# A change to a kernel

A Trainium2 kernel in Tile. Each change is traced through the code before it is run; then its result is given, and at the end why.

## The inputs

From the reference program:

~~~python
D_MODEL = 1024
BATCH = 1
SEQ = 2048
DEPTH = 1
GRID_W = 64
CTX_LEN = 256
HG_DIM = 128
HG_WIDTH = D_MODEL // 2
HG_HEADS = HG_WIDTH // HG_DIM
MLP_WIDTH = D_MODEL - HG_WIDTH
MLP_HEADS = 4
MLP_DIM = MLP_WIDTH // MLP_HEADS
MLP_CHUNK = 128
SCAN_CHUNK = 32
MIX_WIDTH = HG_WIDTH + MLP_WIDTH
PROJ_WIDTH = 5 * HG_WIDTH + 2 * MLP_WIDTH
D_FF = 2816
CONV_W = 3
EPS = 1e-6
kernel_name = "hybrid_hgrn2_gmlp_dit_prefix"
_drawn_inputs = setup_inputs
def setup_inputs(seed: int = 0) -> dict:
    key = jax.random.key(seed)
    ks = jax.random.split(key, 22)
    nrm = jax.random.normal
    L, D, F = DEPTH, D_MODEL, D_FF
    return {
        "x": nrm(ks[0], (BATCH, SEQ, D), jnp.float32),
        "c": nrm(ks[1], (BATCH, D), jnp.float32),
        "ctx": nrm(ks[2], (BATCH, CTX_LEN, D), jnp.float32),
        "c_ctx": nrm(ks[3], (D,), jnp.float32),
        "w_ada": nrm(ks[4], (L, D, 6 * D), jnp.float32) * (0.5 * D ** -0.5),
        "b_ada": nrm(ks[5], (L, 6 * D), jnp.float32) * 0.02,
        "norm_mix": 1.0 + 0.1 * nrm(ks[6], (L, D), jnp.float32),
        "norm_ffn": 1.0 + 0.1 * nrm(ks[7], (L, D), jnp.float32),
        "w_in": nrm(ks[8], (L, D, PROJ_WIDTH), jnp.float32) * D ** -0.5,
        "lb_logits_fwd": nrm(ks[9], (L, HG_WIDTH), jnp.float32),
        "lb_logits_bwd": nrm(ks[10], (L, HG_WIDTH), jnp.float32),
        "hg_norm": 1.0 + 0.1 * nrm(ks[11], (L, HG_WIDTH), jnp.float32),
        "sgu_norm_g": 1.0 + 0.1 * nrm(ks[12], (L, MLP_WIDTH), jnp.float32),
        "sgu_norm_b": 0.02 * nrm(ks[13], (L, MLP_WIDTH), jnp.float32),
        "w_spatial": nrm(ks[14], (L, MLP_HEADS, MLP_CHUNK, MLP_CHUNK), jnp.float32) * MLP_CHUNK ** -0.5,
        "b_spatial": 1.0 + 0.1 * nrm(ks[15], (L, MLP_HEADS, MLP_CHUNK), jnp.float32),
        "w_out": nrm(ks[16], (L, MIX_WIDTH, D), jnp.float32) * MIX_WIDTH ** -0.5,
        "w_up": nrm(ks[17], (L, D, 2 * F), jnp.float32) * D ** -0.5,
        "conv_w": nrm(ks[18], (L, CONV_W, CONV_W, F), jnp.float32) / CONV_W,
        "conv_b": 0.02 * nrm(ks[19], (L, F), jnp.float32),
        "w_down": nrm(ks[20], (L, F, D), jnp.float32) * F ** -0.5,
        "norm_final": 1.0 + 0.1 * nrm(ks[21], (D,), jnp.float32),
    }
def setup_inputs(seed=0):
    import zlib
    import numpy as np
    out = dict(_drawn_inputs(seed))
    spreads = {}
    factors = {'ctx': 200.0,
     'c_ctx': 123.725,
     'hg_norm': 3.737,
     'sgu_norm_g': 3.804,
     'sgu_norm_b': 25.181,
     'b_spatial': 3.641,
     'conv_b': 8.0}
    for name, (base, spread) in spreads.items():
        noise = np.random.default_rng([zlib.crc32(name.encode()), seed]).standard_normal(out[name].shape)
        drawn = base * np.exp(spread * noise) if base else spread * noise
        out[name] = __import__('jax').numpy.asarray(drawn.astype(out[name].dtype))
    for name, factor in factors.items():
        out[name] = (out[name] * factor).astype(out[name].dtype)
    return out
~~~

## The kernel

This version passes the check below. Parts that the changes do not touch are left out, as marked.

~~~python
from contextlib import ExitStack
import numpy as np
import concourse.bass as bass
from concourse import mybir
from concourse.masks import make_identity
from concourse._compat import with_exitstack
F32 = mybir.dt.float32
F32R = mybir.dt.float32r
BF16 = mybir.dt.bfloat16
U8 = mybir.dt.uint8
AF = mybir.ActivationFunctionType
ALU = mybir.AluOpType
PSUM = bass.MemoryType.PSUM
DRAM = bass.MemoryType.DRAM
P = 128
D = 1024
NK = D // P
SEQ = 2048
TH = SEQ // 2
NCH = TH // P
CTX = 256
HW = 512
NH = 4
FF = 2816
NF = FF // P
GW = 64
RH = TH // GW
EPS = 1e-6
LV = [1, 2, 4, 8, 16, 32, 64]
AL = 512
def level_masks():
    i = np.arange(P)
    m = []
    for b in LV:
        same = (i[:, None] // (2 * b)) == (i[None, :] // (2 * b))
        opp = (i[:, None] // b) != (i[None, :] // b)
        m.append(same & opp)
    m.append(np.eye(P, dtype=bool))
    return np.ascontiguousarray(np.stack(m, 1).reshape(P, 8 * P).astype(np.float32))
def view(t, off, dims):
    return bass.AP(t.tensor, t.offset + off, [list(t.ap[0])] + [list(d) for d in dims])
class Tensor:
    def __init__(self, engine):
        self.engine, self.t = engine, 0.0
    def matmul(self, out, lhsT, rhs, **kw):
        n = 1
        for _, count in rhs.ap[1:]:
            n *= count
        self.t += n / 2400 + 0.0135 if rhs.dtype == F32R else 2 * max(0.112, n / 1200 + 0.005)
        return self.engine.matmul(out, lhsT, rhs, **kw)
    def transpose(self, out, in_, identity):
        self.t += 0.109
        return self.engine.transpose(out, in_, identity)
@with_exitstack
def tile_trunk(ctx, tc, x, c, cx, c_ctx, w_ada, b_ada, norm_mix, norm_ffn, w_in, hg_norm, sgu_g, sgu_b,
               w_sp, b_sp, w_out, w_up, conv_w, conv_b, w_down, norm_final, masks, out):
    nc = tc.nc
    V, S, G, T = nc.vector, nc.scalar, nc.gpsimd, Tensor(nc.tensor)
    ld = nc.sync.dma_start
    st = nc.sync.dma_start
    pin = tc.keep_in_program_order
    x = x[0]
    w_ada, w_in, w_out, w_up, w_down = w_ada[0], w_in[0], w_out[0], w_up[0], w_down[0]
    cst = ctx.enter_context(tc.tile_pool(name="cst", bufs=1))
    dr = ctx.enter_context(tc.tile_pool(name="dr", bufs=1, space=DRAM))
    ident = cst.tile([P, P], F32, name="ident")
    make_identity(nc, ident)
    ones = cst.tile([P, P], F32, name="ones")
    G.memset(ones, 1.0)
    vec = cst.tile([P, 50], F32, name="vec")
    taps = cst.tile([P, 9 * NF], F32, name="taps")
    mhalf = cst.tile([P, 8], F32, name="mhalf")
    G.memset(mhalf, -0.5)
    nmix, nffn, hgn, sgg, sgb, cvb = (vec[:, 0:8], vec[:, 8:16], vec[:, 16:20], vec[:, 20:24], vec[:, 24:28], vec[:, 28:50])
    a1 = cst.tile([P, 2, 8], F32, name="a1")
    s1 = cst.tile([P, 2, 8], F32, name="s1")
    a2 = cst.tile([P, 8], F32, name="a2")
    s2 = cst.tile([P, 8], F32, name="s2")
    cs2 = cst.tile([P, 8, 2], F32, name="cs2")
    g_d = dr.tile([2, D], F32, name="g_d")
    oT_d = [dr.tile([P, NK, TH], F32, name=f"oT{hh}") for hh in range(2)]
    xh_d = dr.tile([P, NK, TH], F32, name="xh_d")
    xl_d = dr.tile([P, NK, TH], F32, name="xl_d")
    wo_d = dr.tile([P, NK, 2, D], F32, name="wo_d")
    xn_d = [dr.tile([P, D], F32, name=f"xn{i}") for i in range(2 * NCH)]
    def rstd(pool, ss, n, scale, bias=EPS):
        r = pool.tile([P, 8], F32, tag="rs", name="rs")
        G.tensor_scalar(out=r[:, :n], in0=ss, scalar1=scale, scalar2=bias, op0=ALU.mult, op1=ALU.add)
        r2 = pool.tile([P, 8], F32, tag="rs2", name="rs2")
        G.tensor_tensor(out=r2[:, :n], in0=r[:, :n], in1=mhalf[:, :n], op=ALU.pow)
        return r2
    def split(hi, lo, raw, eng=None, keep=lambda i: i):
        keep(S.copy(hi, raw))
        (eng or G).tensor_sub(lo, raw, hi.bitcast(F32))
    def mm3(ps, lhi, llo, rhi, rlo, first, last):
        T.matmul(ps, lhi, rhi, start=first, stop=False)
        T.matmul(ps, lhi, rlo, start=False, stop=False)
        T.matmul(ps, llo, rhi, start=False, stop=last)
    class Pump:
        def __init__(self):
            self.tasks, self.soon, self.at = [], [], 0.0
        def add(self, g):
            self.tasks.append(g)
        def later(self, fn, wait):
            self.soon.append((T.t + wait, fn))
        def step(self):
            while self.tasks:
                try:
                    wait = next(self.tasks[0])
                except StopIteration:
                    self.tasks.pop(0)
                    continue
                self.at = T.t + wait
                return
        def slot(self):
            due = [fn for at, fn in self.soon if at <= T.t]
            self.soon = [e for e in self.soon if e[0] > T.t]
            for fn in due:
                fn()
            if self.tasks and T.t >= self.at:
                self.step()
        def drain(self):
            while self.tasks:
                self.step()
        def flush(self):
            while self.soon:
                todo, self.soon = self.soon, []
                for _, fn in todo:
                    fn()
    hg_q, bg_q = Pump(), Pump()
    def slot():
        hg_q.slot()
        bg_q.slot()
    es1, esh, esk, esw = ExitStack(), ExitStack(), ExitStack(), ExitStack()
    with es1:
        ps = es1.enter_context(tc.tile_pool(name="ps1", bufs=1, space=PSUM, reuse_waits="tile"))
        p1 = es1.enter_context(tc.tile_pool(name="p1", bufs=1, reuse_waits="tile"))
        pm = es1.enter_context(tc.tile_pool(name="pm", bufs=1, reuse_waits="tile"))
        pk = esk.enter_context(tc.tile_pool(name="pk", bufs=1, side="right", reuse_waits="tile"))
        ph = esh.enter_context(tc.tile_pool(name="ph", bufs=1, side="right", reuse_waits="tile"))
        wa = [p1.tile([P, NK, TH], F32, tag=t, name="wa", align_bytes=AL) for t in ("xl", "xh")]
        wsT = pm.tile([P, NH, P], F32, name="wsT")
        rh = pm.tile([P, NH, P], F32, name="rh")
        msk = pm.tile([P, 8, P], U8, name="msk")
        hf = [pm.tile([P, P], F32, name=f"hf{h}") for h in range(NH)]
        hb = [pm.tile([P, P], F32, name=f"hb{h}") for h in range(NH)]
        tb0 = [pm.tile([P, NCH], F32, name=f"tb0_{h}") for h in range(NH)]
        def bank(tag):
            return ps.tile([P, 512], F32, tag=tag, name=tag, bufs={"pj": 3, "sc": 2, "mi": 3}[tag])
        def raw_tile():
            return p1.tile([P, D], F32, tag="raw", name="raw", bufs=3)
        w_n, w_raw, w_free = [0], {}, [0, 1]
        def load_raw(key):
            raw = raw_tile().rearrange("p (k c) -> p k c", c=P)
            ld(raw, w_in[:, key[0]:key[0] + P].rearrange("(k p) c -> p k c", p=P))
            w_raw[key] = raw
        def split_w(key):
            if key not in w_raw:
                load_raw(key)
            raw, at = w_raw.pop(key), w_free.pop(0)
            hi = p1.tile([P, NK, P], F32R, tag=f"whi{at}", name="whi", align_bytes=AL)
            lo = p1.tile([P, NK, P], F32R, tag=f"wlo{at}", name="wlo", align_bytes=AL)
            w_n[0] += 1
            split(hi, lo, raw, V if w_n[0] < 8 or w_n[0] < 20 and w_n[0] % 2 else G)
            return hi, lo, at
        def x_sums():
            return pm.tile([P, 8], F32, tag="xss", name="xss", bufs=2)
        def x_square(xs, ss, i0=0):
            for i, xt in enumerate(xs):
                jk = pm.tile([P, D], BF16, tag="acc", name="xjk")
                S.activation(jk, xt, AF.Square, accum_out=ss[:, i0 + i:i0 + i + 1])
        def x_scale(xs, ss):
            r = rstd(pm, ss[:, :len(xs)], len(xs), 1.0 / D)
            for i, xt in enumerate(xs):
                V.tensor_scalar(out=xt, in0=xt, scalar1=r[:, i:i + 1], scalar2=None, op0=ALU.mult)
        def x_mod(pt, which, k, hi, lo, n, eng):
            fl = pm.tile([P, 512], F32, tag="sig", name="xfl", bufs=2)
            V.tensor_scalar(out=fl[:, :n], in0=pt, scalar1=a1[:, which, k:k + 1], scalar2=s1[:, which, k:k + 1],
                            op0=ALU.mult, op1=ALU.add)
            split(hi, lo, fl[:, :n], eng)
        def rows_of(src, t0, n):
            return [src[(t0 + i) * P:(t0 + i + 1) * P, :] for i in range(n)]
        cc = pm.tile([P, 2, 8], F32, name="cc")
        ld(cc[:, 0, :], c[0].rearrange("(p k) -> p k", k=8))
        ld(cc[:, 1, :], c_ctx.rearrange("(p k) -> p k", k=8))
        sg = pm.tile([P, 2, 8], F32, name="sg")
        S.activation(sg, cc, AF.Sigmoid)
        V.tensor_mul(cs2.rearrange("p k w -> p w k"), cc, sg)
        wv = w_ada.rearrange("(p k) e -> p k e", k=8)
        wts, rows = {}, {}
        pct = [bank("mi"), bank("mi"), bank("mi"), bank("sc")]
        xc = [raw_tile() for i in range(2)]
        acc = ph.tile([P, 2, 512], F32, tag="S", name="acc")
        G.memset(acc, 0.0)
        def load_ada(g, n):
            for q in range(2):
                t = wa[n // 2][:, 4 * (n % 2) + 2 * q:4 * (n % 2) + 2 * q + 2, :]
                wts[g, q] = t.rearrange("p a (b e) -> p (a b) e", e=512)
                ld(wts[g, q], wv[:, 4 * q:4 * q + 4, g * 512:(g + 1) * 512])
        def load_bias(g, tag):
            rows[g] = pm.tile([2, 512], F32, tag=tag, name="rows", bufs=2 if tag == "ot" else 1)
            ld(rows[g], b_ada[0:1, g * 512:(g + 1) * 512].broadcast_to([2, 512]))
        def ada_rows(g):
            pa = bank("pj")
            for k in range(8):
                T.matmul(pa[:2, :], cs2[:, k, :], wts[g, k // 4][:, k % 4, :], start=(k == 0), stop=(k == 7))
            V.tensor_add(rows[g], rows[g], pa[:2, :])
            pv = bank("pj")
            for j in range(4):
                T.transpose(pv[:, 2 * j:2 * j + 2], rows[g][:, j * P:(j + 1) * P], ident[:2, :2])
            put_ada(g, [pv[:, w:8:2] for w in range(2)])
        def put_ada(g, cols):
            sl = slice(4 * (g % 2), 4 * (g % 2) + 4)
            for w in range(2):
                if g < 2:
                    V.tensor_copy(s1[:, w, sl], cols[w])
                else:
                    V.scalar_tensor_tensor(out=a1[:, w, sl], in0=cols[w], scalar=1.0, in1=nmix[:, sl],
                                           op0=ALU.add, op1=ALU.mult)
        chl = pk.tile([P, NK, CTX], F32R, tag="F", name="ch", align_bytes=AL)
        cll = ph.tile([P, NK, CTX], F32R, tag="Q", name="cl", align_bytes=AL)
        def ctx_mod(k):
            x_mod(pct[k // 2][:, (k % 2) * 256:(k % 2) * 256 + 256], 1, k, chl[:, k, :], cll[:, k, :], CTX,
                  V if k % 2 else G)
        load_ada(2, 0)
        for i in range(2):
            ld(xc[i], cx[0][i * P:(i + 1) * P, :])
        load_bias(2, "ot")
        for w in range(2):
            ld(acc[0:1, w, :], b_ada[0:1, 0:512])
        load_ada(0, 1)
        vr = pm.tile([50, P], F32, tag="gu", name="vr", bufs=2)
        for a, n, r0 in ((norm_mix[0], 8, 0), (norm_ffn[0], 8, 8), (hg_norm[0], 4, 16), (sgu_g[0], 4, 20),
                         (sgu_b[0], 4, 24), (conv_b[0], 22, 28)):
            ld(vr[r0:r0 + n, :], a.rearrange("(r p) -> r p", p=P))
        load_ada(1, 2)
        load_bias(1, "ot")
        load_raw((0, CTX))
        load_ada(3, 3)
        load_bias(3, "acc")
        nxt = {}
        pv = bank("sc")
        T.transpose(pv[:, :50], vr, ident[:50, :50])
        V.tensor_copy(vec, pv[:, :50])
        ada_rows(2)
        ss = x_sums()
        x_square(xc, ss)
        x_scale(xc, ss)
        for k in range(NK):
            for i in range(2):
                o = (k % 2) * 256 + i * P
                T.transpose(pct[k // 2][:, o:o + P], xc[i][:, k * P:(k + 1) * P], ident)
        for k in range(8):
            for w in range(2):
                V.scalar_tensor_tensor(out=acc[:, w, :], in0=wts[0, k // 4][:, k % 4, :], scalar=cs2[:, k, w:w + 1],
                                       in1=acc[:, w, :], op0=ALU.mult, op1=ALU.add)
        nxt[0, CTX] = split_w((0, CTX))
        load_raw((HW, CTX))
        load_raw((2 * HW, CTX))
        xg = [ph.tile([P, D], F32, tag=t, name="xg", bufs=2) for t in ("vt", "vt", "sgt", "sgt")]
        x_rows = [x[i * P:(i + 1) * P, :] for i in range(2 * NCH)]
        for i in range(4):
            ld(xg[i], x_rows[i])
        ada_rows(1)
        pz = bank("pj")
        for w in range(2):
            for j in range(4):
                o = 2 * (4 * w + j)
                T.matmul(pz[:, o:o + 2], acc[:, w, j * P:(j + 1) * P], ones[:, :2], start=True, stop=True)
        put_ada(0, [pz[:, 8 * w:8 * w + 8:2] for w in range(2)])
        for k in range(4):
            ctx_mod(k)
        nxt[HW, CTX] = split_w((HW, CTX))
        ada_rows(3)
        for k in range(4, NK):
            ctx_mod(k)
        xl = p1.tile([P, NK, TH], F32R, tag="xl", name="xl", align_bytes=AL)
        xh = p1.tile([P, NK, TH], F32R, tag="xh", name="xh", align_bytes=AL)
        def x_first(g0, xs):
            for k in range(NK):
                pt = bank("mi")
                for i in range(4):
                    T.transpose(pt[:, i * P:(i + 1) * P], xs[i][:, k * P:(k + 1) * P], ident)
                sl = slice(g0 * P, g0 * P + 512)
                x_mod(pt, 0, k, xh[:, k, sl], xl[:, k, sl], 512, V if k % 2 else G)
                if k % 2:
                    yield 1.6
        done = set()
        def x_start():
            xk = [pk.tile([P, 2, D], F32, tag="K", name="xk", bufs=2, align_bytes=AL) for i in range(2)]
            xs = [xk[i // 2][:, i % 2, :] for i in range(4)]
            ss, ss2 = x_sums(), x_sums()
            for q in range(2):
                x_square(xg[2 * q:2 * q + 2], ss, 2 * q)
                for i in range(2 * q, 2 * q + 2):
                    ld(xs[i], x_rows[4 + i])
                if q:
                    x_scale(xg, ss)
                yield 2.0
            for i, w in enumerate(x_first(0, xg)):
                if i in (1, 2):
                    x_square(xs[2 * i - 2:2 * i], ss2, 2 * i - 2)
                if i == 3:
                    x_scale(xs, ss2)
                yield w
            done.add("x0a")
            yield 3.0
            yield from x_first(4, xs)
        def x_second():
            xk = pk.tile([P, 2, D], F32, tag="K", name="xk2", bufs=2, align_bytes=AL)
            sp = pk.tile([P, 4, 512], F32R, tag="K", name="sp", bufs=2, align_bytes=AL)
            xs = [xk[:, 0, :], xk[:, 1, :]]
            n = 0
            for g in range(0, NCH, 2):
                for i in range(2):
                    ld(xs[i], x_rows[NCH + g + i])
                yield 6.0
                ss = x_sums()
                x_square(xs, ss)
                x_scale(xs, ss)
                yield 6.0
                for k in range(0, NK, 2):
                    pt = bank("mi")
                    for kk in range(2):
                        for i in range(2):
# ... lines 326 to 335 left out
        def misc():
            for l in range(0, 8, 4):
                mf = pm.tile([P, 4, P], F32, tag="gu", name="mf", bufs=2)
# ... lines 339 to 341 left out
            wsr = pm.tile([P, NH, P], F32, tag="nt", name="wsr", bufs=2)
            ld(wsr, w_sp[0].rearrange("h p q -> p h q"))
            bsb = pm.tile([P, NH, P], F32, tag="nt", name="bsb", bufs=2)
# ... lines 345 to 358 left out
        def conv_taps():
            cw = conv_w[0].rearrange("a b (f p) -> (a b f) p", p=P)
            for i in range(2):
                tr = pm.tile([99, P], F32, tag="nt", name="tr", bufs=2)
                ld(tr, cw[i * 99:(i + 1) * 99, :])
                yield 5.0
                pv = bank("mi")
                T.transpose(pv[:, :99], tr, ident[:99, :99])
                V.tensor_copy(taps[:, i * 99:(i + 1) * 99], pv[:, :99])
        def level_update(arr, W, B, tot, kk):
            n = W // (2 * B)
            nb = W // B
            o = view(arr, 0, [[2 * B, n], [W + B, 2], [1, B]])
            if kk:
                t = view(tot, nb + 1, [[2, n], [-(nb + 1), 2], [0, B]])
            else:
                t = view(tot, 1, [[2, n], [nb - 1, 2], [0, B]])
            V.tensor_mul(o, o, t)
        def next_tot(tot, W, B):
            nb = W // B
            od = B in (1, 4, 16, 64)
            t2 = ph.tile([P, 2 * (W // (2 if od else 4))], F32, tag=f"T{int(od)}", name="tot")
            t2 = t2[:, :nb].rearrange("p (d n) -> p d n", d=2)
            V.tensor_mul(t2, tot[:, :, 0::2], tot[:, :, 1::2])
            return t2
        def run_banks(banks, peek=None):
            keys = [(b[0], b[2]) for b in banks]
            tail = [(peek, 512)] if peek is not None else []
            for i, (col, n0, n, sink, pre) in enumerate(banks):
# ... lines 388 to 407 left out
                if keys[i] not in keys[i + 1:]:
                    w_free.append(nxt.pop(keys[i])[2])
        def tile_banks(col, sink, W=TH, pre=None):
            return [(col, n0, min(512, W), sink, pre if n0 == 0 else None) for n0 in range(0, W, 512)]
        def sink_gate(F, K, d_t, d_k):
            def f(n0, n, pj):
                S.activation(F[:, d_t, n0:n0 + n], pj, AF.Sigmoid)
                S.activation(K[:, d_k, n0:n0 + n], pj, AF.Sigmoid, scale=-1.0)
            return f
        def sink_gate_x(F, K, d_t, d_k):
            def f(n0, n, pj):
                S.activation(F[:, d_t, n0:n0 + n], pj, AF.Sigmoid)
                if d_k == 0:
                    o = view(K, n0, [[2, n // 2], [TH + 1, 2]])
                else:
                    o = view(K, n0 + TH, [[2, n // 2], [1 - TH, 2]])
                S.activation(o, pj.rearrange("p (m h) -> p m h", h=2), AF.Sigmoid, scale=-1.0)
            return f
        def level_keys(K, B, tot):
            W, nb = TH, TH // B
            K2 = pk.tile([P, 2, W], F32, tag="K", name="K2", bufs=2, align_bytes=AL)
# ... lines 429 to 445 left out
        def sink_v(vt):
            def f(n0, n, pj):
                vc = pm.tile([P, 512], F32, tag="vv", name="vv", bufs=2)
                S.copy(vc[:, :n], pj)
                def g():
                    pt = bank("mi")
                    for i in range(n // P):
                        T.transpose(pt[:, i * P:(i + 1) * P], vc[:, i * P:(i + 1) * P], ident)
                    S.copy(vt[:, n0:n0 + n], pt[:, :n])
                hg_q.later(g, 2.2)
            return f
        def ctx_state(h, F, K, vt):
# ... lines 458 to 467 left out
            kt = ph.tile([P, 512], F32, tag="on", name="ckt", bufs=2)
# ... lines 469 to 475 left out
            for d, dst in ((0, hf[h]), (1, hb[h])):
                a, b = (0, 1) if d == 0 else (1, 0)
                t = ph.tile([P, P], F32, tag="cdh", name="cdh", bufs=2)
# ... lines 479 to 482 left out
        def need(q, what):
            while what not in done:
                assert q.tasks
                q.step()
        def marked(g, what):
            yield from g
            done.add(what)
        cS = ph.tile([P, 4, CTX], F32, tag="S", name="cS")
        cf = ph.tile([P, NCH + 1, P], F32, tag="fs", name="cf")
        cb = ph.tile([P, NCH + 1, P], F32, tag="bst", name="cb")
# ... lines 493 to 500 left out
            def pre(h=h):
                if h >= 2:
                    need(hg_q, ("ctx", h - 2))
                if h:
                    F, K, vt = sets[(h - 1) % 2]
                    hg_q.add(marked(ctx_state(h - 1, F, K, vt), ("ctx", h - 1)))
# ... lines 507 to 510 left out
        def ctx_last():
            hg_q.add(marked(ctx_state(NH - 1, *sets[1]), ("ctx", NH - 1)))
        qb_d = [dr.tile([P, TH], F32, name=f"qb{h}") for h in range(NH)]
        op_d = [dr.tile([P, TH], F32, name=f"op{h}") for h in range(NH)]
        dh_d = [dr.tile([P, TH], F32, name=f"dh{h}") for h in range(NH)]
        sg_d = [dr.tile([P, TH], F32, name=f"sg{h}") for h in range(NH)]
        def sgu(hh, h):
            z, u = {}, {}
            def both(n0):
                if n0 in z and n0 in u:
                    zt = z.pop(n0)
                    G.tensor_mul(zt, zt, u.pop(n0))
                    st(oT_d[hh][:, 4 + h, n0:n0 + 512], zt)
            def su(n0, n, pj):
                u[n0] = pm.tile([P, 512], F32, tag="gu", name="gu", bufs=2)
                S.activation(u[n0], pj, AF.Gelu)
                both(n0)
            def sv(n0, n, pj):
                gv = pm.tile([P, 512], F32, tag="vv", name="gv", bufs=2)
                S.activation(gv, pj, AF.Gelu)
                def ln():
# ... lines 532 to 534 left out
                    bs = pm.tile([P, 4, 6], F32, tag="bs", name="bs", bufs=2)
                    mv = pm.tile([P, 4, 2], F32, tag="mv", name="mv", bufs=2)
# ... lines 537 to 540 left out
                    nt = pm.tile([P, 512], F32, tag="nt", name="nt", bufs=2)
# ... lines 542 to 544 left out
                    def mix():
                        pz = bank("mi")
                        for i in range(4):
                            T.matmul(pz[:, i * P:(i + 1) * P], nt[:, i * P:(i + 1) * P], wsT[:, h, :],
                                     start=True, stop=True)
                        V.scalar_tensor_tensor(out=nt.rearrange("p (c q) -> p c q", q=P),
                                               in0=pz.rearrange("p (c q) -> p c q", q=P), scalar=sgg[:, h:h + 1],
                                               in1=view(rh, h * P, [[0, 4], [1, P]]), op0=ALU.mult, op1=ALU.add)
                        z[n0] = nt
                        both(n0)
# ... lines 555 to 557 left out
        def o_norm(o):
            ss = ph.tile([P, 4], F32, tag="oss", name="oss", bufs=2)
            for i in range(4):
                jk = ph.tile([P, P], BF16, tag="ojk", name="ojk", bufs=2)
                S.activation(jk, o[:, i * P:(i + 1) * P], AF.Square, accum_out=ss[:, i:i + 1])
            r = rstd(ph, ss, 4, 1.0 / P)
            on = ph.tile([P, 512], F32, tag="on", name="on", bufs=2)
            V.tensor_mul(on.rearrange("p (c q) -> p c q", q=P), o.rearrange("p (c q) -> p c q", q=P),
                         view(r, 0, [[1, 4], [0, P]]))
            return on
        def o_gate(hh, h, g0, on, sg):
            pt = bank("mi")
            for i in range(4):
                T.transpose(pt[:, i * P:(i + 1) * P], on[:, i * P:(i + 1) * P], ident)
            ot = pm.tile([P, 512], F32, tag="ot", name="ot", bufs=2)
            V.scalar_tensor_tensor(out=ot, in0=pt, scalar=hgn[:, h:h + 1], in1=sg[:, g0:g0 + 512],
                                   op0=ALU.mult, op1=ALU.mult)
            st(oT_d[hh][:, h, g0:g0 + 512], ot)
# ... lines 576 to 588 left out
        def hg(hh, h, F, K, qs, vt, sgt):
            kd = ph.tile([P, TH], F32, tag="T1", name="kd")
            G.tensor_add(kd, K[:, 0, :], K[:, 1, :])
            Q = ph.tile([P, 2, TH], F32, tag="Q", name="Q", align_bytes=AL)
# ... lines 593 to 595 left out
            sc = ph.tile([P, NCH, P], F32, tag="S", name="sc")
# ... lines 597 to 605 left out
            for l, B in enumerate(LV):
# ... lines 607 to 619 left out
                K = level_keys(K, B, tot)
# ... lines 621 to 624 left out
            kt = pk.tile([P, 2, TH], F32, tag="K", name="kt", bufs=2, align_bytes=AL)
# ... lines 626 to 636 left out
            fs = ph.tile([P, NCH + 1, P], F32, tag="fs", name="fs")
            bs_ = ph.tile([P, NCH + 1, P], F32, tag="bst", name="bs_")
# ... lines 639 to 658 left out
            for g in range(0, NCH, 4):
# ... lines 660 to 670 left out
                else:
                    ot = pm.tile([P, 512], F32, tag="ot", name="op", bufs=2)
# ... lines 673 to 681 left out
        def wo_load(t):
            ld(t.bitcast(F32), wo_d[:, len(wo)])
            wo.append(t)
        def wo_early(tag):
            wo_load(pk.tile([P, 2, D], F32R, tag=tag, name="wo", bufs=2 if tag == "K" else 1, align_bytes=AL))
        def deferred(h):
            t = ph.tile([P, 2, TH], F32, tag="Q", name="Qb", align_bytes=AL)
            Qb, sgt = t[:, 0, :], t[:, 1, :]
            op = ph.tile([P, TH], F32, tag="S", name="op")
            bs_ = ph.tile([P, NCH + 1, P], F32, tag="bst", name="bs2")
# ... lines 692 to 712 left out
        def ada_block(e):
            col = 2 * D + e * 512
            acc = pm.tile([P, 512], F32, tag="acc", name="acc")
# ... lines 716 to 727 left out
            if e in (0, 1, 6, 7):
                T.matmul(pa[:1, :], ones[:, :1], acc, start=True, stop=True)
                gr = pm.tile([P, 512], F32, tag="ot", name="gr", bufs=2)
# ... lines 731 to 741 left out
        def w_out_ops():
            for k in range(NK):
                for n in range(2):
# ... lines 745 to 750 left out
                    hi = pm.tile([P, 512], F32, tag="acc", name="wo_hi")
# ... lines 752 to 756 left out
        def silu(dst, scale):
            def f(n0, n, pj):
                t = pm.tile([P, 512], F32, tag="sig", name="sig", bufs=2)
                S.activation(t, pj, AF.Sigmoid)
                V.scalar_tensor_tensor(out=dst[:, n0:n0 + n], in0=pj, scalar=scale, in1=t, op0=ALU.mult, op1=ALU.mult)
            return f
        def head(hh, h):
# ... lines 764 to 766 left out
            def pre_v():
                if before[0] >= 0:
                    need(hg_q, (before[0], before[1], "end"))
                t["sgt"] = ph.tile([P, TH], F32, tag="sgt", name="sgt", bufs=2)
                t["vt"] = ph.tile([P, TH], F32, tag="vt", name="vt", bufs=2)
            def pre_q():
                if prev[0] >= 0:
                    need(hg_q, (prev[0], prev[1], "diag"))
                t["qs"] = ph.tile([P, TH], F32, tag="qs", name="qs")
            def pre_g():
                if prev[0] >= 0:
                    need(hg_q, (prev[0], prev[1], "keys"))
                else:
                    need(bg_q, "x1")
                    for e in range(8):
                        bg_q.add(ada_block(e))
                    bg_q.add(w_out_ops())
                    bg_q.add(conv_taps())
                t["F"] = pk.tile([P, 2, TH], F32, tag="F", name="F", align_bytes=AL)
                t["K"] = pk.tile([P, 2, TH], F32, tag="K", name="K", bufs=2, align_bytes=AL)
            def post():
                hg_q.add(marked(hg(hh, h, t["F"], t["K"], t["qs"], t["vt"], t["sgt"]), (hh, h, "end")))
                if hh == 1:
                    hg_q.add(deferred(h))
            front = tile_banks(4 * HW + h * P, lambda: silu(t["sgt"], 1.0), TH, pre_v)
            front += tile_banks(2 * HW + h * P, lambda: sink_v(t["vt"]))
            front += tile_banks(3 * HW + h * P, lambda: silu(t["qs"], float(P) ** -0.5), TH, pre_q)
# ... lines 794 to 796 left out
        def sgu_banks(hh, h):
            t = {}
            def pre():
                need(bg_q, "misc")
                t["s"] = sgu(hh, h)
            cu, cv = 5 * HW + h * P, 6 * HW + h * P
            return tile_banks(cv, lambda: t["s"][1], TH, pre) + tile_banks(cu, lambda: t["s"][0])
        def with_post(banks, post):
            col, n0, n, sink, pre = banks[0]
            def both():
                post()
                if pre is not None:
                    pre()
            return [(col, n0, n, sink, both)] + banks[1:]
# ... lines 811 to 821 left out
        def sgu_part(hh, h, which):
            if (hh, h) not in half_s:
                half_s[hh, h] = sgu_banks(hh, h)
            return half_s[hh, h][:2] if which == "v" else half_s[hh, h][2:]
# ... lines 826 to 852 left out
        def open_wo():
# ... lines 854 to 856 left out
            pw = esw.enter_context(tc.tile_pool(name="pw", bufs=1, side="right", reuse_waits="tile"))
            first_o.append(lambda: pw.tile([P, 2, NK, P], F32R, tag="o", name="o", align_bytes=AL))
            early = len(wo)
            def load():
                raw = raw_tile().rearrange("p (k c) -> p k c", c=P)
                ld(raw, oT_d[0][:, :, 0:P])
                for k in range(early, NK):
                    wo_load(pw.tile([P, 2, D], F32R, name=f"wo{k}", align_bytes=AL))
                yield 17.0
                o = first_o[0]()
                split(o[:, 0], o[:, 1], raw, V, pin)
                first_o.append(o)
                yield 0.0
# ... lines 870 to 872 left out
        def wo_hook():
            if pre0 is not None:
                pre0()
            nxt[seq[-1][0], 512] = split_w((seq[-1][0], 512))
            open_wo()
# ... lines 878 to 882 left out
    pb = ctx.enter_context(tc.tile_pool(name="pb", bufs=1, reuse_waits="tile"))
    px = esx.enter_context(tc.tile_pool(name="px", bufs=1, reuse_waits="tile"))
    ps2 = esp.enter_context(tc.tile_pool(name="ps2", bufs=1, space=PSUM, reuse_waits="tile"))
    NR = 4
    xah = pb.tile([P, NR, 4, 512], F32R, tag="xah", name="xah", align_bytes=AL)
    xal = pb.tile([P, NR - 1, 4, 512], F32R, tag="xal", name="xal", align_bytes=AL)
    def ubank():
        return ps2.tile([P, 512], F32, tag="up", name="up", bufs=4)
    def dbank():
        return ps2.tile([P, 2, 512], F32, tag="dn", name="dn", bufs=2)
    def a_tiles():
        return tuple(px.tile([P, 4, P], F32R, tag=w, name=w, bufs=4, align_bytes=AL) for w in ("Ah", "Al"))
    def v_tile():
        return px.tile([P, TH + GW], F32, tag="cv", name="cv", bufs=3)
    def c_tile():
        return px.tile([P, NK, P], F32R, tag="fl", name="fl", bufs=2, align_bytes=AL)
    def raw_tile2(j):
        return px.tile([P, 4, 2 * P], F32, tag=f"raw{j}", name="raw")
    class Unit:
        def __init__(self, hh, kind, p, slots):
            self.slots = slots
            self.hh, self.kind, self.f = hh, kind, 2 * p
            self.raw, self.A, self.s2 = [], {}, None
        def load_half(self, k):
            col = self.f * P + (FF if self.kind == "g" else 0)
            raw = raw_tile2(self.slots[k])
            ld(raw, w_up[k * 512:(k + 1) * 512, col:col + 2 * P].rearrange("(k p) c -> p k c", p=P))
            self.raw.append(raw)
        def load(self):
            for k in range(2):
                self.load_half(k)
        def prep(self, i):
# ... lines 915 to 918 left out
            if i == 1:
                self.s2 = (c_tile()[:, :4, :].bitcast(F32) if self.slots[0] == 1 else
                           px.tile([P, 4, P], F32, tag="s1", name="s2"))
# ... lines 922 to 940 left out
        at = first[n] if n < 2 else [14 * (n // 2) + 2 * i + 3 * (n % 2) for i in range(7)]
        prods += [(at[i], u, i) for i in range(7)]
    prods = [(u, i) for _, u, i in sorted(prods, key=lambda t: t[0])]
    LOOK = 3
# ... lines 945 to 949 left out
    yd = [dr.tile([P, 2, 7, 4, 512], F32, name=f"yd{hh}") for hh in range(2)]
    def prep(n):
        if n < len(prods):
            prods[n][0].prep(prods[n][1])
            if n in raw_at:
                raw_at[n]()
    with tc.tile_pool(name="po", bufs=1, reuse_waits="tile") as po:
        def second_norm(hh, g0, xs, ss, bank_, first, step):
# ... lines 958 to 962 left out
            for k in range(4):
# ... lines 964 to 977 left out
                hi = px.tile([P, 7, P], F32R, tag="yst", name="yst", bufs=2, align_bytes=AL)
# ... lines 979 to 988 left out
        tiles = [(0, g) for g in range(NCH)] + [(1, g) for g in range(NCH)]
        nt_ = len(tiles)
        def fetch_o(t):
            hh, g = tiles[t]
            raw = raw_tile2(2 * (t % 2 == 0)).rearrange("p a b -> p (a b)").rearrange("p (k c) -> p k c", c=P)
            ld(raw, oT_d[hh][:, :, g * P:(g + 1) * P])
            return raw
        def split_o(t, raw):
            o = po.tile([P, 2, NK, P], F32R, tag="o", name="o", align_bytes=AL) if t % 2 else first_o[0]()
            split(o[:, 0], o[:, 1], raw, V, pin)
            return o
        def fetch_x(t):
            xt = raw_tile2(2 if t == nt_ - 1 else 1 + 2 * (t % 2))
            ld(xt.rearrange("p a b -> p (a b)"), x[t * P:(t + 1) * P, :])
            return xt.rearrange("p a b -> p (a b)")
# ... lines 1004 to 1006 left out
        xs = []
        for t, (hh, g) in enumerate(tiles):
            if g % 2 == 0:
                ss = px.tile([P, 2], F32, tag="ss", name="ss", bufs=2)
# ... lines 1011 to 1045 left out
    gs_d = [dr.tile([P, 2, GW], F32, name=f"gs{f}") for f in range(NF)]
    as_d = [dr.tile([P, GW], F32, name=f"as{f}") for f in range(NF)]
    m_d = [dr.tile([P, SEQ], F32, name=f"m{f}") for f in range(NF)]
    pf = esx.enter_context(tc.tile_pool(name="pf", bufs=1, reuse_waits="tile"))
    B = [[xah[:, i] if i < NR else None, xal[:, i] if i < NR - 1 else None] for i in range(7)]
    far = [(i, w) for i in range(7) for w in range(2) if B[i][w] is None]
    for i, w in far:
        B[i][w] = pf.tile([P, 4, 512], F32R, name=f"y{'hl'[w]}{i}", align_bytes=AL if (i, w) == far[0] else None)
    def load_b(hh, i, w):
        ld(B[i][w].bitcast(F32), yd[hh][:, w, i])
    for i, w in far:
        load_b(0, i, w)
    RW = GW + 2
    gp = [pf.tile([P, RH + 2, RW], F32, name=f"gp{i}") for i in range(4)]
# ... lines 1060 to 1062 left out
    def g_rows(hh, f, n2):
        return view(gp[f % 4], (1 + 2 * n2) * RW + 1, [[4 * RW, 4], [RW, 2], [1, GW]])
    def v_cols(hh, f, n2):
        return view(vals[hh, f], hh * GW + n2 * P, [[2 * P, 4], [1, P]])
    vals, work, tapped = {}, [], set()
    out_v, back = [0], []
    def edge(hh, f):
        e = edges[:, f % 4]
        if hh:
            ld(e[:, 0, :], gs_d[f][:, 1, :])
            ld(e[:, 1, :], as_d[f])
        return e
# ... lines 1075 to 1105 left out
    def conv_step():
        while work:
            for w in work[:2]:
                try:
                    if next(w) != "full":
                        return True
                except StopIteration:
                    work.remove(w)
                    break
            else:
                return False
        return False
    def need(which, key):
        while key not in which:
            if not conv_step():
                back.pop(0)
                out_v[0] -= 1
    def put_m(hh, f):
        vt = vals[hh, f]
        if hh == 0:
            st(m_d[f][:, :TH - GW], vt[:, :TH - GW])
            st(as_d[f], vt[:, TH - GW:TH])
        else:
            st(m_d[f][:, TH - GW:], vt)
        back.append(now[0] + 6)
    def quad(p, kind):
        return p.rearrange("p (j c) -> p j c", c=P) if kind == "a" else p.rearrange("p (j r c) -> p j r c", r=2, c=GW)
    def after(u, i, p):
        hh, f, kind = u.hh, u.f, u.kind
        if i == 0:
            t = pf.tile([P, 2 * 512], F32, tag="keep", name="keep", bufs=2)
# ... lines 1137 to 1145 left out
        c, n2, add = {1: (0, 0, u.u), 4: (1, 1, u.u3), 5: (0, 1, u.u3), 6: (1, 0, u.u)}[i]
# ... lines 1147 to 1172 left out
    NX = NR + NR - 1
    def wd_tile(f):
        if f in (0, NR):
            tag, n = ("xah", NR) if f == 0 else ("xal", NR - 1)
            t = pb.tile([P, n, 2, D], F32R, tag=tag, name="wd_" + tag, align_bytes=AL)
            for i in range(n):
                wd[f + i] = t[:, i, 0, :], t[:, i, 1, :]
        elif f >= NX:
            wd[f] = tuple(pd_.tile([P, D], F32R, name=f"w{w}{f}") for w in "hl")
        return wd[f]
    def load_w(f, raw):
        ld(raw, w_down[f * P:(f + 1) * P, :])
        raws["w", f] = raw
    def load_m(tg, f, raw):
        ld(raw, m_d[f][:, tg * 512:(tg + 1) * 512])
        raws[tg, f] = raw
    def cast_w(f):
        raw = raws.pop(("w", f))
        V.tensor_mul(raw, raw, g2[0])
        split(*wd_tile(f), raw, V)
    def cast_m(tg, f, hi, lo):
        split(hi, lo, raws.pop((tg, f)), V)
        ms[tg, f] = hi, lo
    def down(pds, i, tg, f, halves=(0, 1)):
        m, w = ms[tg, f], wd[f]
        for n in halves:
            mm3(pds[i][:, n, :], m[0][:, i * P:(i + 1) * P], m[1][:, i * P:(i + 1) * P],
                w[0][:, n * 512:(n + 1) * 512], w[1][:, n * 512:(n + 1) * 512], f == 0, f == NF - 1)
# ... lines 1201 to 1205 left out
    NP = len(prods)
# ... lines 1207 to 1211 left out
    for n, (u, i) in enumerate(prods):
# ... lines 1213 to 1217 left out
        hi, lo = u.A[i]
# ... lines 1219 to 1223 left out
        if n == 12:
            edges = px.tile([P, 7, P], F32R, tag="yst", name="edges", bufs=2, align_bytes=AL).bitcast(F32)
# ... lines 1226 to 1245 left out
    ps3 = ctx.enter_context(tc.tile_pool(name="ps3", bufs=1, space=PSUM, reuse_waits="tile"))
    def groups():
        return [ps3.tile([P, 2, 512], F32, tag="dn", name="dn", bufs=4) for i in range(4)]
# ... lines 1249 to 1253 left out
    pd_ = ctx.enter_context(tc.tile_pool(name="pd", bufs=1, reuse_waits="tile"))
    def row_tile():
        return pd_.tile([P, D], F32, tag="xt", name="xt", bufs=3)
    def vec_tile(src):
        t = pd_.tile([P, D], F32, tag="vb", name="vb")
        ld(t, src.broadcast_to([P, D]))
        return t
    seq = [(tg, f) for tg in range(4) for f in range(NF)]
    def load(n):
        if n < len(seq):
            tg, f = seq[n]
            if tg == 0:
                load_w(f, row_tile())
            load_m(tg, f, pd_.tile([P, 512], F32, tag="mr", name="mr", bufs=2))
    def cast(n):
        if n < len(seq):
            tg, f = seq[n]
            if tg == 0:
                cast_w(f)
            cast_m(tg, f, *(pd_.tile([P, 512], F32R, tag=t, name=t, bufs=2) for t in ("mh", "ml")))
    xts = {}
    def residual(ti, halves=None):
        xts[ti] = halves or [row_tile()]
        w = D // len(xts[ti])
        for j, t in enumerate(xts[ti]):
            ld(t, xn_d[ti][:, j * w:j * w + w])
    def finish(ti, pd):
        xt = xts.pop(ti)
        ss = pd_.tile([P, 2], F32, tag="ss", name="ss", bufs=3)
# ... lines 1283 to 1309 left out
    for n in range(3, len(seq)):
        tg, f = seq[n]
        if f == NF - 1 and tg == 3:
            residual(15, [pd_.tile([P, 512], F32, tag="mr", name="mr", bufs=2) for i in range(2)])
# ... lines 1314 to 1354 left out
_INS = ["x", "c", "ctx", "c_ctx", "w_ada", "b_ada", "norm_mix", "norm_ffn", "w_in", "hg_norm", "sgu_norm_g", "sgu_norm_b",
        "w_spatial", "b_spatial", "w_out", "w_up", "conv_w", "conv_b", "w_down", "norm_final"]
def kernel(**inputs):
# ... lines 1358 to 1363 left out
    args = [nc.dram_tensor(n, a.shape, mybir.dt.from_np(a.dtype), kind="ExternalInput").ap() for n, a in arrays.items()]
    out = nc.dram_tensor("out_0_dram", (1, SEQ, D), F32, kind="ExternalOutput").ap()
# ... lines 1366 to 1370 left out
~~~

## The check

Each version is built for the chip and then run in the instruction-level simulator with its race detector on. The run must end, and the outputs must be finite and agree with the reference within bounds. A version can fail by a data race, a semaphore race, a deadlock, NaN or inf, wrong values, a read of memory that it has not written, or a refusal by the build. The simulator fills memory that was never written with NaN and refuses most reads of bytes that still belong to an earlier tile. Tile gives a tile its slot at its first write; tiles of one tag take their slots in the order in which the code first writes them, while other ready work may be reordered; a deadlock over slots is found when the kernel is built.

## Change 1, to the kernel above

~~~diff
--- before.py
+++ after.py
@@ -154,14 +154,14 @@
             raw = raw_tile().rearrange("p (k c) -> p k c", c=P)
             ld(raw, w_in[:, key[0]:key[0] + P].rearrange("(k p) c -> p k c", p=P))
             w_raw[key] = raw
-        def split_w(key):
+        def split_w(key, eng=None):
             if key not in w_raw:
                 load_raw(key)
             raw, at = w_raw.pop(key), w_free.pop(0)
             hi = p1.tile([P, NK, P], F32R, tag=f"whi{at}", name="whi", align_bytes=AL)
             lo = p1.tile([P, NK, P], F32R, tag=f"wlo{at}", name="wlo", align_bytes=AL)
             w_n[0] += 1
-            split(hi, lo, raw, V if w_n[0] < 8 or w_n[0] < 20 and w_n[0] % 2 else G)
+            split(hi, lo, raw, eng or (V if w_n[0] < 8 or w_n[0] < 20 and w_n[0] % 2 else G))
             return hi, lo, at
         def x_sums():
             return pm.tile([P, 8], F32, tag="xss", name="xss", bufs=2)
@@ -184,31 +184,36 @@
         ld(cc[:, 0, :], c[0].rearrange("(p k) -> p k", k=8))
         ld(cc[:, 1, :], c_ctx.rearrange("(p k) -> p k", k=8))
         sg = pm.tile([P, 2, 8], F32, name="sg")
-        S.activation(sg, cc, AF.Sigmoid)
-        V.tensor_mul(cs2.rearrange("p k w -> p w k"), cc, sg)
         wv = w_ada.rearrange("(p k) e -> p k e", k=8)
-        wts, rows = {}, {}
+        wts, rows, pa, nxt = {}, {}, {}, {}
         pct = [bank("mi"), bank("mi"), bank("mi"), bank("sc")]
         xc = [raw_tile() for i in range(2)]
         acc = ph.tile([P, 2, 512], F32, tag="S", name="acc")
         G.memset(acc, 0.0)
-        def load_ada(g, n):
-            for q in range(2):
-                t = wa[n // 2][:, 4 * (n % 2) + 2 * q:4 * (n % 2) + 2 * q + 2, :]
+        def load_ada(g, qs=(0, 1)):
+            for q in (qs,) if isinstance(qs, int) else qs:
+                t = wa[g // 2][:, 4 * (g % 2) + 2 * q:4 * (g % 2) + 2 * q + 2, :]
                 wts[g, q] = t.rearrange("p a (b e) -> p (a b) e", e=512)
                 ld(wts[g, q], wv[:, 4 * q:4 * q + 4, g * 512:(g + 1) * 512])
         def load_bias(g, tag):
             rows[g] = pm.tile([2, 512], F32, tag=tag, name="rows", bufs=2 if tag == "ot" else 1)
             ld(rows[g], b_ada[0:1, g * 512:(g + 1) * 512].broadcast_to([2, 512]))
-        def ada_rows(g):
-            pa = bank("pj")
-            for k in range(8):
-                T.matmul(pa[:2, :], cs2[:, k, :], wts[g, k // 4][:, k % 4, :], start=(k == 0), stop=(k == 7))
-            V.tensor_add(rows[g], rows[g], pa[:2, :])
+        def ada_products(g, q):
+            if q == 0:
+                pa[g] = bank("pj")
+            for k in range(4 * q, 4 * q + 4):
+                pin(T.matmul(pa[g][:2, :], cs2[:, k, :], wts[g, q][:, k % 4, :], start=(k == 0), stop=(k == 7)))
+        def ada_columns(g):
+            V.tensor_add(rows[g], rows[g], pa.pop(g)[:2, :])
             pv = bank("pj")
             for j in range(4):
                 T.transpose(pv[:, 2 * j:2 * j + 2], rows[g][:, j * P:(j + 1) * P], ident[:2, :2])
             put_ada(g, [pv[:, w:8:2] for w in range(2)])
+        def ada_sums(k0, k1):
+            for k in range(k0, k1):
+                for w in range(2):
+                    pin(V.scalar_tensor_tensor(out=acc[:, w, :], in0=wts[1, k // 4][:, k % 4, :], scalar=cs2[:, k, w:w + 1],
+                                               in1=acc[:, w, :], op0=ALU.mult, op1=ALU.add))
         def put_ada(g, cols):
             sl = slice(4 * (g % 2), 4 * (g % 2) + 4)
             for w in range(2):
@@ -219,61 +224,70 @@
                                            op0=ALU.add, op1=ALU.mult)
         chl = pk.tile([P, NK, CTX], F32R, tag="F", name="ch", align_bytes=AL)
         cll = ph.tile([P, NK, CTX], F32R, tag="Q", name="cl", align_bytes=AL)
-        def ctx_mod(k):
-            x_mod(pct[k // 2][:, (k % 2) * 256:(k % 2) * 256 + 256], 1, k, chl[:, k, :], cll[:, k, :], CTX,
-                  V if k % 2 else G)
-        load_ada(2, 0)
-        for i in range(2):
-            ld(xc[i], cx[0][i * P:(i + 1) * P, :])
-        load_bias(2, "ot")
-        for w in range(2):
-            ld(acc[0:1, w, :], b_ada[0:1, 0:512])
-        load_ada(0, 1)
-        vr = pm.tile([50, P], F32, tag="gu", name="vr", bufs=2)
-        for a, n, r0 in ((norm_mix[0], 8, 0), (norm_ffn[0], 8, 8), (hg_norm[0], 4, 16), (sgu_g[0], 4, 20),
-                         (sgu_b[0], 4, 24), (conv_b[0], 22, 28)):
-            ld(vr[r0:r0 + n, :], a.rearrange("(r p) -> r p", p=P))
-        load_ada(1, 2)
-        load_bias(1, "ot")
-        load_raw((0, CTX))
-        load_ada(3, 3)
-        load_bias(3, "acc")
-        nxt = {}
-        pv = bank("sc")
-        T.transpose(pv[:, :50], vr, ident[:50, :50])
-        V.tensor_copy(vec, pv[:, :50])
-        ada_rows(2)
-        ss = x_sums()
-        x_square(xc, ss)
-        x_scale(xc, ss)
-        for k in range(NK):
-            for i in range(2):
-                o = (k % 2) * 256 + i * P
-                T.transpose(pct[k // 2][:, o:o + P], xc[i][:, k * P:(k + 1) * P], ident)
-        for k in range(8):
-            for w in range(2):
-                V.scalar_tensor_tensor(out=acc[:, w, :], in0=wts[0, k // 4][:, k % 4, :], scalar=cs2[:, k, w:w + 1],
-                                       in1=acc[:, w, :], op0=ALU.mult, op1=ALU.add)
-        nxt[0, CTX] = split_w((0, CTX))
-        load_raw((HW, CTX))
-        load_raw((2 * HW, CTX))
+        def ctx_mod(k, eng):
+            x_mod(pct[k // 2][:, (k % 2) * 256:(k % 2) * 256 + 256], 1, k, chl[:, k, :], cll[:, k, :], CTX, eng)
         xg = [ph.tile([P, D], F32, tag=t, name="xg", bufs=2) for t in ("vt", "vt", "sgt", "sgt")]
         x_rows = [x[i * P:(i + 1) * P, :] for i in range(2 * NCH)]
-        for i in range(4):
-            ld(xg[i], x_rows[i])
-        ada_rows(1)
-        pz = bank("pj")
-        for w in range(2):
-            for j in range(4):
-                o = 2 * (4 * w + j)
-                T.matmul(pz[:, o:o + 2], acc[:, w, j * P:(j + 1) * P], ones[:, :2], start=True, stop=True)
-        put_ada(0, [pz[:, 8 * w:8 * w + 8:2] for w in range(2)])
-        for k in range(4):
-            ctx_mod(k)
-        nxt[HW, CTX] = split_w((HW, CTX))
-        ada_rows(3)
-        for k in range(4, NK):
-            ctx_mod(k)
+        with tc.manual_schedule(engines={mybir.EngineType.Activation, mybir.EngineType.Pool, mybir.EngineType.SP}):
+            load_ada(2)
+            for i in range(2):
+                ld(xc[i], cx[0][i * P:(i + 1) * P, :])
+            vr = pm.tile([50, P], F32, tag="gu", name="vr", bufs=2)
+            for a, n, r0 in ((norm_mix[0], 8, 0), (norm_ffn[0], 8, 8), (hg_norm[0], 4, 16), (sgu_g[0], 4, 20),
+                             (sgu_b[0], 4, 24), (conv_b[0], 22, 28)):
+                S.dma_start(vr[r0:r0 + n, :], a.rearrange("(r p) -> r p", p=P))
+            load_bias(2, "ot")
+            for q in range(2):
+                load_ada(0, q)
+                load_ada(1, q)
+            load_bias(0, "ot")
+            for w in range(2):
+                ld(acc[0:1, w, :], b_ada[0:1, 512:1024])
+            load_bias(3, "acc")
+            load_ada(3)
+            load_raw((0, CTX))
+            S.activation(sg, cc, AF.Sigmoid)
+            V.tensor_mul(cs2.rearrange("p k w -> p w k"), cc, sg)
+            ss = x_sums()
+            x_square(xc, ss)
+            ada_products(2, 0)
+            pv = bank("sc")
+            T.transpose(pv[:, :50], vr, ident[:50, :50])
+            V.tensor_copy(vec, pv[:, :50])
+            ada_products(2, 1)
+            ada_columns(2)
+            x_scale(xc, ss)
+            ada_sums(0, 4)
+            ada_products(0, 0)
+            for k in range(NK):
+                for i in range(2):
+                    o = (k % 2) * 256 + i * P
+                    T.transpose(pct[k // 2][:, o:o + P], xc[i][:, k * P:(k + 1) * P], ident)
+            load_raw((HW, CTX))
+            ada_products(0, 1)
+            ada_columns(0)
+            ada_sums(4, 5)
+            for k in range(4):
+                ctx_mod(k, G)
+                if k == 1:
+                    ada_sums(5, 6)
+            ada_products(3, 0)
+            load_raw((2 * HW, CTX))
+            for i in range(4):
+                ld(xg[i], x_rows[i])
+            ada_sums(6, 8)
+            nxt[0, CTX] = split_w((0, CTX), G)
+            ada_products(3, 1)
+            pz = bank("pj")
+            for w in range(2):
+                for j in range(4):
+                    o = 2 * (4 * w + j)
+                    T.matmul(pz[:, o:o + 2], acc[:, w, j * P:(j + 1) * P], ones[:, :2], start=True, stop=True)
+            ada_columns(3)
+            put_ada(1, [pz[:, 8 * w:8 * w + 8:2] for w in range(2)])
+            for k in range(4, NK):
+                ctx_mod(k, V)
+            nxt[HW, CTX] = split_w((HW, CTX), V)
         xl = p1.tile([P, NK, TH], F32R, tag="xl", name="xl", align_bytes=AL)
         xh = p1.tile([P, NK, TH], F32R, tag="xh", name="xh", align_bytes=AL)
         def x_first(g0, xs):
@@ -293,7 +307,7 @@
             for q in range(2):
                 x_square(xg[2 * q:2 * q + 2], ss, 2 * q)
                 for i in range(2 * q, 2 * q + 2):
-                    ld(xs[i], x_rows[4 + i])
+                    pin(ld(xs[i], x_rows[4 + i]))
                 if q:
                     x_scale(xg, ss)
                 yield 2.0
~~~

### Trace

1. The diff, in order.
- `split_w` gains `eng`; tags `whi`/`wlo`, and the engine of the subtraction.
- The Sigmoid into `sg` and the product into `cs2` move below the loads.
- `load_ada(g, qs)` now places group g in `wa[g // 2]`, half `g % 2`. `ada_rows` splits into pinned `ada_products` and `ada_columns`, on `pj` banks. `ada_sums` accumulates group 1 instead of group 0 into `acc`.
- `ctx_mod` takes its engine.
- The opening sequence is rewritten inside `tc.manual_schedule` for Activation, Pool and SP. The `vr` loads move to the `S` queue, the biases change, and the tags `ot`, `acc`, `raw`, `gu`, `vt`, `sgt` are touched.
- In `x_start` the loads of `xs` are pinned.

2. Index check of the weights. For g = 0, q = 0 the slice of `wa[0]` is 0:2; q = 1 gives 2:4. For g = 1 the slices are 4:6 and 6:8. For g = 2 and 3 they are the same slices of `wa[1]`. Each slice holds 2 x 1024 = 2048 floats, which is 4 rows of 512. The eight slices are disjoint and all inside `NK` = 8. `ada_products(g, q)` reads k = 4q..4q+3 with `wts[g, q][:, k % 4, :]`, so k = 0, 3, 4 and 7 read rows 0, 3, 0 and 3. `ada_sums` uses `wts[1, k // 4]`, and its ranges 0-4, 4-5, 5-6 and 6-8 cover each k once.

3. Does the swap of groups 0 and 1 keep the values? Row 0 of `acc` is loaded from `b_ada[0:1, 512:1024]`, the bias of group 1, after `G.memset(acc, 0.0)`. The ones-matmul sums the partitions, so the bias enters once. `put_ada(1, ...)` then has `sl` = 4:8 and writes `s1`. Group 0 goes through `load_bias(0, "ot")` and `ada_columns(0)` to `s1[:, w, 0:4]`. Columns 0:4 of `a1` come from group 2 and columns 4:8 from group 3. All eight columns of both are produced by the right group.

4. Is anything read before its writer in program order? `cs2` is written before `ada_products(2, 0)`. `vec`, hence `nmix`, is copied before `ada_columns(2)`. `ctx_mod(0..3)` needs `a1` and `s1` at 0:4, from `ada_columns(2)` and `ada_columns(0)`, both above it. `ctx_mod(4..7)` follows `ada_columns(3)` and `put_ada(1, ...)`. The `vr` pieces are 8+8+4+4+4+22 = 50 rows, all written before the transpose. `nxt` is now made in the line with `wts`. Every reader stands below its writer, and Tile derives the waits from that order, the new queue of the `vr` loads included.

5. PSUM `pj`, 3 slots. First writes in order: `pa[2]` slot 0, its `pv` slot 1, `pa[0]` slot 2, its `pv` slot 0 after the add of group 2, `pa[3]` slot 1 after `put_ada(2)`, `pz` slot 2 after the add of group 0, and the last `pv` slot 0 after `put_ada(0)`. None waits on a later tile. Each group accumulates alone in its bank: `start` only at k = 0, `stop` at k = 7, with other matmuls between writing other banks. The Trainium skill's PSUM page says `first_mm` clears bits in its own bank and quadrants only, so the split halves of a group are not disturbed. The `pz` matmuls are each start-and-stop on separate columns.

6. `sc` has 2 slots: the `pv` of `vr` and `pct[3]`. `mi` has 3: `pct[0..2]`. Later `mi` tiles wait for `ctx_mod`. No new holder was added.

7. Tag `acc` in `pm` has one slot. `load_bias(3, "acc")` writes `rows[3]` there before `x_square(xc, ss)` writes `jk` in the same tag. So the square must wait until `ada_columns(3)` has read `rows[3]`, although that call stands much lower. With Activation now in program order, is this a cycle? Activation stands at `x_square`. What does `ada_columns(3)` need?
- `rows[3]` and `wts[3, *]`: on SP, their loads precede `load_raw((0, CTX))`, and nothing before them waits for a slot (`raw` has 3: two `xc` and this one).
- `cs2`: the Sigmoid stands before the square on Activation.
- `pa[3]`, `pz` and the last `pv`: by step 5 they need the adds, `put_ada(2)`, `put_ada(0)` and `acc`.
- `acc`: needs `ada_sums`, which needs only weights, `cs2`, bias and the early memset.
None needs the squares, `rstd` on Pool, or an SP load after `load_raw((HW, CTX))`. The previous version also wrote `rows[3]` before the square and released it in a late `ada_rows(3)`, so the same inversion was already resolved by the reordering of PE and Vector work.

8. The pins are the new ties on PE and Vector. In PE program order the `xc` transposes stand between `ada_products(0, 0)` and `ada_products(0, 1)`. On Vector, `x_scale` stands before `ada_sums(0, 4)`. If a pinned instruction held its place against every instruction of its engine, `ada_products(3, 0)` would wait for the transposes, those for `x_scale`, that for `x_square`, and that for `rows[3]`: a cycle. If pins order only pinned instructions among themselves, the chain is products 2,2,0,0,3,3 and sums 0..7, none of which depends on the squares. `manual_schedule` names three engines and leaves PE and Vector out, and pinning single calls would have little point beyond that if it froze the whole stream. The printed lines favour the relative reading but do not define it, so this stays a risk and not a finding.

9. SP in order: `load_raw((HW, CTX))` waits for an `xc` slot, freed by the transposes. Behind it are `load_raw((2 * HW, CTX))` and the four `xg` loads. The transposes need no load from behind it, by step 7. `xg` uses fresh slots of `vt` and `sgt`, 2 each.

10. Pool and Activation in order: `rstd`, then the subtractions of `ctx_mod(0..3, G)`, then `split_w((0, CTX), G)`. Activation has the matching copies in the same order, then those of k = 4..7 and `split_w((HW, CTX), V)`. `fl` in tag `sig` has 2 slots; each is freed by a copy and a subtraction standing at the same place in both streams, so trip k = 2 waits for k = 0 only. The halves k = 4..7 subtract on Vector, with SBUF operands, and Pool touches no PSUM anywhere here.

11. `w_free` starts at [0, 1]: the two `split_w` calls take 0 and 1 as before. `ot` holds `rows[2]` and `rows[0]`, exactly 2. Pinned `xs` loads go into two fresh `K` slots in their own order. No space is added.

12. `run_banks`, `ctx_state`, `misc` and `x_second` are partly left out; they receive `nxt`, `chl`, `cll` and `a1`, `s1` in the same form as before.

13. Weighing: indices, biases, banks and write-before-read order all close. The riskiest access is the `jk` write in the one-slot `acc` tag behind `rows[3]`. It closes through `load_bias(3, "acc")` and `load_ada(3)` standing ahead of every blocked SP load, and through PE and Vector being outside the manual engines. The remaining doubt is the reach of the pins in step 8, which would show as a deadlock at build. The forecast is a pass.

Verdict before the run: it passes the check (chance of passing: 66 in 100).

### Result

The version deadlocked.

~~~text
DeadlockException: Deadlock detected!
Tile xjk_180 (needed by I-181, InstActivation from kernel.py::171) is waiting for a slot of tag 'acc' of pool 'pm' (bufs=1); all of that tag's slots are held by rows_171.
Tile raw_239 (needed by I-240, InstDMACopy from kernel.py::155) is waiting for a slot of tag 'raw' (without tag= or offset=, a tile's tag is its name) of pool 'p1' (bufs=3); all of that tag's slots are held by raw_138, raw_139, raw_175.
If the tiles on a line above must be live at the same time, raise bufs= for their tag or give some of them another tag.
  line 1380, in kernel: with _tile.TileContext(nc) as tc:
~~~

## Trying a fix

Step 8 found this cycle, conditionally: `xjk_180` lacks the one `acc` slot, held by `rows_171` (`rows[3]`); `raw_239`, for `(HW, CTX)`, waits behind it for an `xc` slot. Loading that bias after `x_square(xc, ss)` removes the inversion, however far the pins reach.

~~~diff
--- before.py
+++ after.py
@@ -244,5 +244,4 @@
             for w in range(2):
                 ld(acc[0:1, w, :], b_ada[0:1, 512:1024])
-            load_bias(3, "acc")
             load_ada(3)
             load_raw((0, CTX))
@@ -251,4 +250,5 @@
             ss = x_sums()
             x_square(xc, ss)
+            load_bias(3, "acc")
             ada_products(2, 0)
             pv = bank("sc")
~~~

The squares now take `acc` first and need only `xc`, loaded earlier on SP; `rows[3]` follows and is read by `ada_columns(3)`. SP waits there for the squares, but `load_ada(3)` and `load_raw((0, CTX))` already stand ahead. No tag or byte is added, and the printed opening's slots now close in program order. A second tie through the pinned `xs` loads in the partly hidden later code is the remaining risk; a pass is likely. Chance of passing: 82 in 100.

The patched version passed the check.

The run confirms that taking the inversion out of `acc` lets the build and the check pass; the patched version was not run on a chip. It does not show how far the pins reach. The patch cures the fault for the check and gives up only the early load of `rows[3]`. "need only `xc`" is too narrow: on Activation the squares also stand behind the Sigmoid and the `vr` loads.

## Why change 1 failed

Rule: a one-slot tile must be releasable without anything ordered behind its next owner's first write. That the change broke it at `acc` follows from the code and the message; that the pins close the way back is only likely, since the message names no pinned instruction. Before the change no pin and no manual region covered these lines, so `ada_rows(3)` could run ahead of the squares.

On a chip. The build stops while the instructions are being ordered, so no program exists and nothing reaches a chip.

The trace in hindsight. Step 8 wrote down the likely cycle and then set it aside: "The printed lines favour the relative reading but do not define it". One ground offered was that `manual_schedule` leaves PE and Vector out, which says nothing of what a pin orders there. The other was that pinning single calls "would have little point" otherwise, which is a guess about intent. `pin = tc.keep_in_program_order` is printed, and its name points to the engine's program order.

Step 7's "None needs the squares" held only with Tensor and Vector free to reorder. It also leaned on the previous version having resolved the same inversion, although the change pins the very matmuls and sums that had to run ahead. Step 13 then rested on "PE and Vector being outside the manual engines", though the pins of step 8 could order both.

The safe test needed no reading of the pins: going down from `load_bias(3, "acc")` to `ada_columns(3)`, the squares stand between. The patched version puts that load below them, so the slot is handed on in program order. Step 9 rightly saw that the `raw` load waits for the transposes, so it is a consequence and not a second fault. The slot orders of step 5 recount correctly.

To carry over. When a change pins instructions or fixes an engine's order, recheck every one-slot tag whose holder is released lower in the code than its next owner's first write. An inversion that free reordering used to resolve can become a cycle.
